# A change to a kernel

A Trainium2 kernel in raw Bass. Each change is traced through the code before it is run; then its result is given, and at the end why.

## The inputs

From the reference program:

~~~python
D_MODEL = 1024
BATCH = 1
SEQ = 512
DEPTH = 1
DEC_BATCH = 1
DEC_SEQ = 32
PAST_LEN = 256
CHUNK = 64
GMLP_CHUNK = 128
GMLP_GROUPS = 8
WIDTH_A = D_MODEL
GMLP_HEAD = WIDTH_A // GMLP_GROUPS
WIDTH_B = D_MODEL
CONV_WIDTH = 3
D_FF = ((8 * D_MODEL // 3 + 255) // 256) * 256
EPS = 1e-6
SPLITS = (WIDTH_A, WIDTH_A, WIDTH_B, WIDTH_B, WIDTH_B, D_MODEL, D_MODEL)
IN_COLS = sum(SPLITS)
SPLIT_IDX = tuple(int(i) for i in np.cumsum(SPLITS)[:-1])
kernel_name = "hybrid_gmlp_shortconv_streaming_step"
_drawn_inputs = setup_inputs
def setup_inputs(seed: int = 0) -> dict:
    key = jax.random.key(seed)
    ks = jax.random.split(key, 20)
    f32 = jnp.float32
    def nrm(k, shape, scale):
        return jax.random.normal(k, shape, f32) * scale
    return {
        "x_prompt": nrm(ks[0], (BATCH, SEQ, D_MODEL), 1.0),
        "x_sample": nrm(ks[1], (DEC_BATCH, DEC_SEQ, D_MODEL), 1.0),
        "state_conv": nrm(ks[2], (DEPTH, DEC_BATCH, CONV_WIDTH - 1, WIDTH_B), 1.0),
        "norm_mix": 1.0 + nrm(ks[3], (DEPTH, D_MODEL), 0.02),
        "w_in": nrm(ks[4], (DEPTH, D_MODEL, IN_COLS), D_MODEL ** -0.5),
        "gmlp_ln_g": 1.0 + nrm(ks[5], (DEPTH, WIDTH_A), 0.02),
        "gmlp_ln_b": nrm(ks[6], (DEPTH, WIDTH_A), 0.02),
        "w_s": nrm(ks[7], (DEPTH, GMLP_GROUPS, GMLP_CHUNK, GMLP_CHUNK), GMLP_CHUNK ** -0.5),
        "b_s": 1.0 + nrm(ks[8], (DEPTH, GMLP_GROUPS, GMLP_CHUNK), 0.02),
        "conv_w": nrm(ks[9], (DEPTH, CONV_WIDTH, WIDTH_B), CONV_WIDTH ** -0.5),
        "w_pa": nrm(ks[10], (DEPTH, WIDTH_A, D_MODEL), WIDTH_A ** -0.5),
        "w_pb": nrm(ks[11], (DEPTH, WIDTH_B, D_MODEL), WIDTH_B ** -0.5),
        "w_o": nrm(ks[12], (DEPTH, D_MODEL, D_MODEL), 0.5 * D_MODEL ** -0.5),
        "norm_ffn": 1.0 + nrm(ks[13], (DEPTH, D_MODEL), 0.02),
        "w_gate": nrm(ks[14], (DEPTH, D_MODEL, D_FF), D_MODEL ** -0.5),
        "w_up": nrm(ks[15], (DEPTH, D_MODEL, D_FF), D_MODEL ** -0.5),
        "w_down": nrm(ks[16], (DEPTH, D_FF, D_MODEL), 0.5 * D_FF ** -0.5),
        "norm_final": 1.0 + nrm(ks[17], (D_MODEL,), 0.02),
    }
def setup_inputs(seed=0):
    import zlib
    import numpy as np
    out = dict(_drawn_inputs(seed))
    spreads = {}
    factors = {'gmlp_ln_g': 20.011,
     'gmlp_ln_b': 20.207,
     'b_s': 21.651,
     'norm_ffn': 6.997,
     'norm_final': 23.437,
     'state_conv': 3.262}
    for name, (base, spread) in spreads.items():
        noise = np.random.default_rng([zlib.crc32(name.encode()), seed]).standard_normal(out[name].shape)
        drawn = base * np.exp(spread * noise) if base else spread * noise
        out[name] = __import__('jax').numpy.asarray(drawn.astype(out[name].dtype))
    for name, factor in factors.items():
        out[name] = (out[name] * factor).astype(out[name].dtype)
    return out
~~~

## The kernel

This version passes the check below. Parts that the changes do not touch are left out, as marked.

~~~python
from contextlib import ExitStack
import concourse.bass as bass
from concourse import mybir
F32 = mybir.dt.float32
F32R = mybir.dt.float32r
ALU = mybir.AluOpType
ACT = mybir.ActivationFunctionType
P = 128
EPS = 1e-6
PHASES = {
    "v": (1, 4, 2),
    "mix": (1, 4, 2),
# ... lines 13 to 38 left out
QUADS = tuple((kind, n) for n in range(4) for kind in "ChAB") + tuple(("G", n) for n in range(4))
KINDS = "BChAG"
MB_TURN = 6
PAIRS = (4, 4, 3)
# ... lines 43 to 51 left out
FFN = ffn_units()
# ... lines 53 to 83 left out
def trunk_kernel(nc, x_t, cols, w_in, w_quads, ln_g, ln_b, w_s, b_s, w_pa, w_pb, w_o, w_gate, w_up, w_down_quads, w_down_ends, w_down, norm_final,
                 y_prompt, y_sample, conv_prompt, conv_sample, v_sample):
    D = w_in.shape[1]
    NP, NS = y_prompt.shape[1], y_sample.shape[1]
    N = NP + NS
    HALF = N // 2
    KD = D // P
    NF2 = 2 * PAIRS[2]
# ... lines 92 to 103 left out
    ENDS = len(QUADS) + FFN.index(("down", 2, 0))
# ... lines 105 to 110 left out
    QG = len(QUADS)
    QE = QG + len(FFN)
# ... lines 113 to 115 left out
    with ctx:
# ... lines 117 to 181 left out
        y_sq, _ = sb("y_sq", [P, 2, N], at=at + 4 * D)
        y_sum, _ = sb("y_sum", [P, N], at=at + 4 * D + 8 * N)
# ... lines 184 to 224 left out
        tile_hi = (hf_hi[:, 3:6, KQ - 1, 0:2 * P], f_hi[:, 0:NF2, KE * P:QUAD])
        tile_lo = (hf_lo[:, 3:6, KQ - 1, 0:2 * P], f_lo[:, 0:NF2, KE * P:QUAD])
        assert NF2 <= 6 and P <= QUAD - KE * P and KE < KQ
# ... lines 228 to 233 left out
        ps_main = ctx.enter_context(nc.psum_tensor("ps_main", [P, 2, 2, 512], F32))
# ... lines 235 to 238 left out
        banks = ((ps_main[:, 0, 1, 0:HALF], ps_main[:, 1, 1, 0:HALF], ps_main[:, 0, 0, 0:HALF]),
                 (ps_t[:, 1, 0:HALF], ps_main[:, 1, 0, 0:HALF], ps_t[:, 0, 0:HALF]))
        firsts = (ps_main[:, 0, :, 0:HALF], ps_t[:, :, 0:HALF])
        def sem(name):
            return ctx.enter_context(nc.semaphore(name))
# ... lines 244 to 342 left out
        last_made = sem("last_made")
        y_turned = sem("y_turned")
        y_in_tok = sem("y_in_tok")
        ysq_done = sem("ysq_done")
        ysum_done = sem("ysum_done")
# ... lines 348 to 360 left out
        def width(q):
            return KE * P if q >= ENDS else QUAD
        def raw_quads(q, slot):
            return w_raw[:, slot, 0:4 * width(q)].rearrange("p (f n) -> p f n", f=4)
        def raw_count(q):
# ... lines 366 to 368 left out
            return ph["ffn"].loads(n // 2, n % 2) + (n % 2 if q >= ENDS else 0)
# ... lines 370 to 386 left out
        def tile_blocks(slot):
            return w_raw[:, slot, 0:NF2 * P]
# ... lines 389 to 397 left out
        def _(sp):
# ... lines 399 to 427 left out
            def load_tile(q, t):
                sp.wait_ge(raw_loaded[1], 16)
                sp.wait_ge(form_lo, NGROUP * q + FORM_AT[5])
                dst = tile_blocks(1).rearrange("p (k n) -> p k n", k=NF2)
                sp.dma_start(dst, row_blocks(w_down, slice(0, NF2 * P), t, P)).then_inc(raw_loaded[1], 16)
# ... lines 433 to 513 left out
            first_end = ENDS - QG
# ... lines 515 to 517 left out
            load_tile(ENDS - 1, KD - 2)
            load_end(first_end + 1)
            sp.wait_ge(form_used, NPROD * ENDS)
# ... lines 521 to 541 left out
        def _(pe):
            def product_half(p, j, s, i, h, blocks, x0, width, ready=None, order=None, opens=True, closes=True):
                pair = p.pair(s, i)
                out = ps_main[:, pair, h, 0:HALF]
# ... lines 546 to 564 left out
            def unit(p, j, s, x0, blocks=KD, ready=None, behind={}, order=None):
                pe.wait_ge(lo_ready, p.unit(j, s))
                for i in range(p.per_unit):
                    pair_free(p, j, s, i)
                    for h in p.halves(i):
                        product_half(p, j, s, i, h, blocks, x0, 2 * P if p.per_unit == 2 else P,
                                     ready if i == 0 and s == 0 else None, order)
                        if (i, h) in behind:
                            behind[i, h]()
# ... lines 574 to 589 left out
            def first_unit():
                def step(k, i, h):
# ... lines 592 to 595 left out
                    out = ps_main[:, i, h, 0:HALF]
# ... lines 597 to 623 left out
            def second_ready(k, h):
                if k == 0:
                    pe.wait_ge(second_lo, 1)
                elif k == KQ:
# ... lines 628 to 683 left out
            for s in range(4):
                unit(p, 0, s, XN, behind=others[s])
# ... lines 686 to 718 left out
            def seven(q, s, first=None, behind={}, bank_b=None, forms=x_forms, h_made=None):
                def there(x, k):
                    pe.wait_ge(xf_ready, NPROD * (first + k) + X_ORDER.index(x) + 1)
                def h_there(x, k):
                    if k == (KE if q >= ENDS else KQ) - 1:
                        pe.wait_ge(hf_ready, h_made + {A11: 2, A12: 2, A22: 2, S3: 3, S1: 3, S2: 4, S4: 5}[x])
                for f in range(NPROD):
# ... lines 726 to 738 left out
                        pe.wait_ge(part_copied, 4 * q + 4)
                    if f == 3 and q in ALONE:
                        pe.wait_ge(third_lo, ALONE.index(q) + 1)
                    else:
                        pe.wait_ge(form_lo, NGROUP * q + FORM_AT[f])
                    product(q, s, f, range(KE if q >= ENDS else KQ), forms, there if first is not None else h_there if h_made is not None else None)
                    if f in behind:
                        behind[f]()
            p = ph["quads"]
            pe.wait_ge(bias_ready, KD)
            pe.wait_ge(dve_out[0], p.taken[0])
            seven(0, 0, first=0, bank_b=p.taken[1], forms=xn_forms)
            for q in range(1, QG):
                seven(q, q % 2, forms=xn_forms)
            p = ph["mb"]
            pe.wait_ge(b_ready, KD)
            pe.wait_ge(*first_free(QG - 2))
            unit(p, 0, 0, B0, behind={(0, 1): lambda: pe.wait_ge(quad_out, 2 * QG)})
            unit(p, 0, 1, B0)
            unit(p, 1, 0, B0)
            unit(p, 1, 1, B0)
            p = ph["out"]
            def block_ready(k, h):
                pe.wait_ge(m_ready, k + 1)
            pe.wait_ge(lo_ready, p.unit(0, 0))
            pair_free(p, 0, 0, 0)
            for h in range(2):
                product_half(p, 0, 0, 0, h, KD, M0, 2 * P, block_ready, range(KD - 1), closes=False)
            for h in range(2):
                product_half(p, 0, 0, 0, h, KD, M0, 2 * P, block_ready, (KD - 1,), opens=False)
            pair_free(p, 0, 0, 1)
            for h in p.halves(1):
                product_half(p, 0, 0, 1, h, KD, M0, 2 * P)
            unit(p, 0, 1, M0)
            unit(p, 1, 0, M0)
            unit(p, 1, 1, M0)
            p = ph["ffn"]
            def norm_sums():
                pe.wait_ge(sum_done, KD + 1)
                for c in range(CH + 1):
                    last = pe.matmul(ps_g[0:ROWS[c], 1, HALF + c:HALF + c + 1], sq_sum[:, c * P:c * P + ROWS[c]],
                                     ones[:, 0:1], start=True, stop=True)
                last.then_inc(sums_turned, 1)
            pe.wait_ge(dve_out[0], p.taken[0])
            seven(QG, 0, first=KQ, behind={4: norm_sums}, bank_b=p.taken[1] - 1)
            seven(QG + 1, 1, behind={2: lambda: spread(r_diag, diag_ready, CH + 1, r_turned)}, bank_b=p.taken[1])
# ... lines 785 to 791 stand in the diff
                for kk in order:
                    k, i = divmod(kk, 2)
                    if t == 0 and k == KE - 1:
                        pe.wait_ge(hf_ready, 5 * (NPAIR - 1) + 2 - i)
                    if t == 0:
                        at = (slice(0, P), 3 + k, KQ - 1, slice(i * P, (i + 1) * P))
                        whi, wlo = hf_hi[at], hf_lo[at]
                    else:
                        at = (slice(0, P), kk, slice(KE * P, QUAD))
                        whi, wlo = f_hi[at], f_lo[at]
                    block = KQ * k + KQ - 1 if (i, h) == (0, 1) else KQ * ((A11, A12)[i] + (h if i else 0)) + k
                    xhi, xlo = hf_hi_flat[:, block, :], hf_lo_flat[:, block, :]
                    pe.matmul(out, whi, xhi, start=(opens and kk == order[0]), stop=False)
                    pe.matmul(out, whi, xlo, start=False, stop=False)
                    last = pe.matmul(out, wlo, xhi, start=False, stop=(closes and kk == order[-1]))
                    if kk in behind:
                        behind[kk]()
                if closes:
                    last.then_inc(tile_done, 1)
            def tile_ahead():
                pe.wait_ge(tile_split, 1)
                for h in range(2):
                    tile_half_products(0, ps_g[:, h, 0:HALF], h, range(NF2 - 2), closes=False)
# ... lines 815 to 821 stand in the diff
                        tile_ahead()
                    behind = {2: lambda: spread(r_diag, root_diag, CH + 1, root_turned)} if n == 4 else turns.get(n, {})
                    seven(QG + n, n % 2, behind=behind, forms=h_forms if kind == "down" else x_forms,
                          h_made=5 * (KQ * c + PAIRS[c] - 1) if kind == "down" and m == 0 else None)
            def turn_last(part):
                pe.wait_ge(y_in_tok, KD - 2)
                pe.wait_ge(last_made, part + 1)
                for c in LAST_CHUNKS[part]:
                    dst = ps_g[0:P, 0, c * P:(c + 1) * P] if c < CH else ps_g[0:NS, 1, 0:P]
                    last = pe.transpose(dst, resid[:, KD - 1, c * P:c * P + ROWS[c]], ident[:, :])
                last.then_inc(y_turned, 1)
            def rest_of_sums():
                pe.wait_ge(ysum_done, KD)
                for c in range(CH + 1):
                    last = pe.matmul(ps_main[0:ROWS[c], 0, 1, P + c:P + c + 1], y_sum[:, c * P:c * P + ROWS[c]], ones[:, 0:1],
                                     start=True, stop=True)
                last.then_inc(yrest_turned, 1)
            def last_sums(part):
                pe.wait_ge(ysq_done, KD + part)
                for c in LAST_CHUNKS[part]:
                    n = ROWS[c]
# ... lines 843 to 853 stand in the diff
        def _(act):
            def split_hi(p, j, s):
                slot = (s + 1) % 2
                act.wait_ge(raw_loaded[slot], 16 * p.loads(j, s + 1))
                wait(act, tile_half, 2 * p.tile(j, s))
                act.copy(w_hi[:, slot, :], w_raw[:, slot, :]).then_inc(hi_ready, 1)
            act.wait_ge(stats_set, 3)
            act.activation(root[:, 0:1], msq[:, 0:1], ACT.Sqrt).then_inc(root_done, 1)
            act.wait_ge(cols_loaded, 16)
            def take_x(k):
                act.wait_ge(x_loaded[k], 16)
                act.activation(act_hi[:, XN + k, :], resid[:, k, :], ACT.Copy,
                               scale=cols64[:, 8 * KD + k:8 * KD + k + 1]).then_inc(x_hi, 1)
            def first_unit(n):
                act.wait_ge(first_loaded[n], 16)
                at = slice(n * 4 * P, (n + 1) * 4 * P)
                act.copy(w_hi[:, 0, at], w_raw[:, 0, at]).then_inc(first_hi, 1)
            def squares(k):
                if k >= 4:
                    act.wait_ge(x_sq_added, max(k - 4, 1))
                act.activation(x_squared[k % 4], resid[:, k, :], ACT.Square).then_inc(x_sq_done, 1)
            p = ph["v"]
            def take_raw(t):
                act.wait_ge(tile_half, 2 * t + 2)
                act.copy(halves(gelu_v[:, t, :]), ps_main[:, t, :, 0:HALF]).then_inc(dve_out[t], 2)
            for k in range(KD):
                take_x(k)
                if k % 2 == 0:
                    first_unit(k // 2)
                if k >= 5:
                    squares(k - 5)
            def second_unit(n, loaded, done):
                act.wait_ge(loaded, 16)
                at = slice(n * UNIT // 2, (n + 1) * UNIT // 2)
                act.copy(w_hi[:, 1, at], w_raw[:, 1, at]).then_inc(done, 1)
            second_unit(0, second_loaded, second_hi)
            squares(3)
            second_unit(1, raw_loaded[1], hi_ready)
            take_raw(0)
            squares(4)
            squares(5)
            take_raw(1)
            squares(6)
            squares(7)
            split_hi(p, 0, 1)
            act.wait_ge(msq_done, 1)
# ... lines 900 to 923 left out
            def take_merge(p, j, s, dst, n):
                for i in range(2):
                    act.wait_ge(tile_half, 2 * p.tile(j, s, i) + 2)
                    act.copy(halves(dst[:, 2 * n + i, :]), ps_main[:, i, :, 0:HALF]).then_inc(dve_out[i], 2)
# ... lines 928 to 1121 left out
                else:
                    act.copy(hf_hi_flat[:, m:KQ * m + KQ:(KQ - 1) * (m + 1)], halves(up_sb[:, 0, :])).then_inc(hf_split, 1)
            def h_sums(n, m):
                act.wait_ge(hsum_made, 3 * n + 1)
                act.copy(hf_hi[:, S3:S1 + 1:2, m, :], halves(gate_sb[:, 0, :])).then_inc(hf_split, 1)
            def h_sum2(n, m):
                act.wait_ge(hsum_made, 3 * n + 2)
                act.copy(hf_hi[:, S2, m, :], up_sb[:, 0, HALF:N]).then_inc(hf_split, 1)
            def h_sum4(n, m):
                act.wait_ge(hsum_made, 3 * n + 3)
                act.copy(s4_hi[m][:], up_sb[:, 1, 0:HALF]).then_inc(hf_split, 1)
            def tile_high(t):
                act.wait_ge(raw_loaded[1], 16 * (raw_count(ENDS + 1) - 1 + 2 * t))
                act.copy(tile_hi[t], tile_form(t, tile_hi[t])).then_inc(tile_cast, 1)
            def y_squares(t):
                b = Y_ORDER[t]
                act.wait_ge(*block_made(b))
                if t >= 2:
                    act.wait_ge(ysum_done, t)
                act.activation(y_sq[:, t % 2, :], resid[:, b, :], ACT.Square).then_inc(ysq_done, 1)
            def load_root():
                act.activation(root[:, 0:1], msq[:, 0:1], ACT.Sqrt).then_inc(root_done, 1)
            def up_free(n, f):
                kind, c, m = FFN[n]
                pair = KQ * c + m
                if kind == "down" and m >= 2:
                    act.wait_ge(parts_taken, KQ * c + m - 1)
                elif kind == "down" and f == 2 and m == (c == 2):
                    act.wait_ge(hf_ready, 5 * min(KQ * (c + 1), NPAIR))
                elif kind == "up" and m == 0 and c:
                    act.wait_ge(parts_taken, KQ * c - 1)
                elif kind == "gate" and m == 1 and c:
                    act.wait_ge(parts_taken, KQ * c)
                elif kind == "up" and m and f == 2:
                    act.wait_ge(hf_ready, 5 * pair)
            def beside(n):
                kind, c, m = FFN[n]
                pair = KQ * c + m
                if n == 0:
                    return {4: root_of_squares}
                if n == 1:
                    return {3: lambda: silu(1, 1), 5: lambda: silu(2, 0)}
                if kind == "up" and pair == NPAIR - 1:
                    return {1: lambda: silu(2 * pair + 1, 1), 2: lambda: tile_high(0), 3: lambda: silu(2 * pair + 2, 0),
                            5: lambda: h_second(pair, m)}
                if kind == "up":
# ... lines 1168 to 1175 stand in the diff
                made = {0: lambda: h_second(pair - 1, k), 1: lambda: h_first(pair - 1, k), 3: lambda: h_sums(pair - 1, k),
                        4: lambda: h_sum2(pair - 1, k), 6: lambda: h_sum4(pair - 1, k)}
                if n == 2:
                    made[5] = root_diagonals
                return made
            def seven(n, others):
                p, q = ph["ffn"], QG + n
                j, s = divmod(n, 2)
                kind, c, m = FFN[n]
                for f in range(NPROD):
                    if n == 0 and f == 1:
                        copy_part(q, s, 4)
                    elif f in COPIED and n:
                        if f in (1, 2):
                            up_free(n, f)
                        copy_part(q, s, f)
                    else:
                        act.wait_ge(form_used, NPROD * q + f + 1)
                    if n == 1 and f == 0:
                        r_diagonals()
                    if n == 1 and f == 2:
                        take_r()
                    if n + 1 < len(FFN):
                        if f == 0:
                            act.wait_ge(raw_loaded[1 - s], 16 * raw_count(q + 1))
                        if f in GROUPS or f == 3 and q + 1 in ALONE:
                            form(q + 1, 1 - s, f)
                    if f in others:
                        others[f]()
            for n in range(len(FFN)):
                seven(n, beside(n))
                if QG + n + 1 == ENDS:
                    h_first(NPAIR - 1, KE - 1)
                    h_sums(NPAIR - 1, KE - 1)
# ... lines 1210 to 1216 stand in the diff
            def last_root(part):
                chunks = slice(LAST_CHUNKS[part][0], LAST_CHUNKS[part][-1] + 1)
                act.wait_ge(msq_done, 4 + part)
                act.activation(root[:, chunks], msq[:, chunks], ACT.Sqrt).then_inc(root_done, 1)
            def last_scale(part):
                c = ACT_Y[part]
                act.wait_ge(y_in_tok, KD + part)
                act.wait_ge(rstd_ready, part + 1)
                act.activation(y_tok[:, c, :], y_tok[:, c, :], ACT.Copy, scale=rstd[:, c:c + 1]).then_inc(y_ready_act, 1)
            last_squares(0)
            last_root(0)
            last_squares(1)
            last_scale(0)
            last_root(1)
            last_scale(1)
        @block.vector
        def _(dve):
            steps = [0]
            def link(ins):
                steps[0] += 1
                ins.then_inc(dve_step, 1)
                dve.wait_ge(dve_step, steps[0])
            def loop(j, first, before, count):
                steps[0] = before + count * (j - first)
            def inverse_root(norm, last=None):
                x, r, t = msq[:], rstd[:], newton[:]
                dve.wait_ge(root_done, norm)
                link(dve.reciprocal(r, root[:]))
                link(dve.tensor_tensor(t, x, r, ALU.mult))
                link(dve.scalar_tensor_tensor(t, t, -0.5, r, ALU.mult, ALU.mult))
                end = dve.scalar_tensor_tensor(r, t, 1.5, r, ALU.add, ALU.mult)
                if last is None:
                    link(end)
                else:
                    end.then_inc(last, 1)
            def split_lo(p, j, s):
                slot = (s + 1) % 2
                dve.wait_ge(hi_ready, p.unit(j, s + 1))
                dve.tensor_tensor(w_lo[:, slot, :], w_raw[:, slot, :], fbits(w_hi[:, slot, :]),
                                  ALU.subtract).then_inc(lo_ready, 1)
            def take_times_r(p, j, s, i, out, r):
                done(p, j, s, i)
                dve.tensor_tensor(halves(out), ps_main[:, i, :, 0:HALF], halves(r[:]),
                                  ALU.mult).then_inc(dve_out[i], 2)
            def psum_half(p, s, i, h, a=0, b=HALF):
                return ps_main[:, p.pair(s, i), h, a:b]
# ... lines 1263 to 1272 left out
            def add_x_squares(k):
                dve.wait_ge(x_sq_done, k + 1)
                if k == 1:
                    dve.tensor_tensor(r_x[:], x_squared[0], x_squared[1], ALU.add).then_inc(x_sq_added, 1)
                else:
                    dve.wait_ge(x_sq_added, k - 1)
                    dve.tensor_tensor(r_x[:], r_x[:], x_squared[k % 4], ALU.add).then_inc(x_sq_added, 1)
# ... lines 1280 to 1285 left out
            def take_raw(t):
                s, i = divmod(t, 2)
                done(p, 0, s, i)
                dve.tensor_copy(halves(gelu_v[:, t, :]), ps_main[:, i, :, 0:HALF]).then_inc(dve_out[i], 2)
# ... lines 1290 to 1303 left out
            dve.tensor_scalar(msq_x[:, 0:NP], ps_t[:, 0, :], 1.0 / D, EPS, ALU.mult, ALU.add)
            dve.tensor_scalar(msq_x[:, NP:N], ps_t[:, 1, 0:NS], 1.0 / D, EPS, ALU.mult, ALU.add).then_inc(msq_done, 1)
# ... lines 1306 to 1311 left out
            dve.scalar_tensor_tensor(r_x[:], newton_x[:], 1.5, r_x[:], ALU.add, ALU.mult).then_inc(rx_ready, 1)
# ... lines 1313 to 1364 left out
            dve.tensor_scalar(msq[:], meanvar[:, :, 1], EPS, None, ALU.add).then_inc(msq_done, 1)
# ... lines 1366 to 1371 left out
            def sample_rows():
# ... lines 1373 to 1376 left out
                dve.tensor_tensor(v_out[:], v_out[:], lnb_rows[:], ALU.add).then_inc(v_rows, 1)
            def add_bias():
                dve.wait_ge(ws_summed, 1)
                for g in range(KD):
                    dve.scalar_tensor_tensor(bs_all[:, g, :], ps_blocks[0][:, g, :], cols64[:, 7 * KD + g:7 * KD + g + 1],
                                             bs_all[:, g, :], ALU.mult, ALU.add).then_inc(bias_ready, 1)
# ... lines 1383 to 1392 left out
            def gate_u(g):
# ... lines 1394 to 1396 left out
                dve.scalar_tensor_tensor(prod_u[:, 0:NP].rearrange("p (c n) -> p c n", c=CH),
                                         ps_g[:, 0, :].rearrange("p (c n) -> p c n", c=CH), col(6, g),
                                         bias.rearrange("p (a n) -> p a n", a=1).to_broadcast((P, CH, P)),
                                         ALU.mult, ALU.add)
                dve.scalar_tensor_tensor(prod_u[:, NP:N], ps_g[:, 1, 0:NS], col(6, g), bias[:, 0:NS],
                                         ALU.mult, ALU.add).then_inc(gate_out, 1)
# ... lines 1403 to 1428 left out
            def sums_of_b(q, s, n, early=False):
                raw, w = raw_quads(q, s), slice(0, width(q))
                if n == 0:
                    wait(dve, form_lo, NGROUP * q - 2 if early else NGROUP * q)
                    dve.tensor_tensor(w_sums[:, 0:2, w], raw[:, B11:B11 + 2, :], raw[:, B12:B12 + 2, :],
                                      ALU.add).then_inc(w_summed, 1)
                else:
                    dve.wait_ge(w_summed, 3 * q + n)
                    dve.tensor_tensor(w_sums[:, n + 1, w], w_sums[:, 0 if n == 1 else 2, w], raw[:, B22 if n == 1 else B21, :],
                                      ALU.add).then_inc(w_summed, 1)
# ... lines 1439 to 1514 left out
            def quad_unit(q, out, behind={}):
                p = ph["quads"]
                j, s = divmod(q, 2)
                def others(n):
                    if n in behind:
                        behind[n]()
# ... lines 1521 to 1554 left out
            def other_taps(n, i):
                m, y = 2 * n + i, conv[:, i, :]
                dve.wait_ge(tap_made, 2 * n + 2 - i)
                link(dve.scalar_tensor_tensor(y, xc[:, 1:1 + CV], col(3, m), y, ALU.mult, ALU.add))
                dve.scalar_tensor_tensor(y, xc[:, 2:2 + CV], col(4, m), y, ALU.mult, ALU.add).then_inc(conv_made, 1)
# ... lines 1560 to 1600 left out
            def merge(n, i):
# ... lines 1602 to 1604 left out
                dve.tensor_tensor(halves(x), halves(x), ps_main[:, i, :, 0:HALF], ALU.mult).then_inc(dve_out[i], 2)
                dve.wait_ge(dve_out[i], p.out_before(n // 2, n % 2, i) + 2)
                dve.tensor_tensor(x, x, m_a[:, m, :], ALU.add).then_inc(m_sum, 1)
# ... lines 1608 to 1620 left out
            def add_out(n, i, h):
# ... lines 1622 to 1625 left out
                dve.tensor_tensor(x, x, psum_half(p, s, i, h), ALU.add).then_inc(dve_out[i], 1)
# ... lines 1627 to 1629 left out
            def add_squares(n, i):
                dve.wait_ge(sq_done, 2 * n + i + 1)
                dve.wait_ge(sum_done, 2 * n + i + 1)
                dve.tensor_tensor(sq_sum[:], sq_sum[:], squared[:, i, :], ALU.add).then_inc(sum_done, 1)
# ... lines 1634 to 1669 left out
            def norm_of_x():
                dve.wait_ge(sums_turned, 1)
                sums = ps_g[:, 1, HALF:HALF + CH + 1]
                dve.tensor_scalar(msq[:, 0:CH], sums[:, 0:CH], 1.0 / D, EPS, ALU.mult, ALU.add)
                dve.tensor_scalar(msq[0:NS, CH:CH + 1], sums[0:NS, CH:CH + 1], 1.0 / D, EPS,
                                  ALU.mult, ALU.add).then_inc(msq_done, 1)
# ... lines 1676 to 1732 left out
            def down_bank(n):
# ... lines 1734 to 1736 left out
                dve.tensor_tensor(x, x, firsts[q % 2], ALU.add).then_inc(firsts_taken, 1)
            def last_of(n):
# ... lines 1739 to 1741 left out
                elif kind == "up":
                    end_up(KQ * c + m, QG + n - 1)
                elif kind == "down":
# ... lines 1745 to 1752 left out
            def gate(n):
# ... lines 1754 to 1769 left out
                elif split:
# ... lines 1771 to 1790 left out
            def up(n):
# ... lines 1792 to 1808 left out
                if q + 1 == ENDS:
                    tile_low(0)
                next_form(n, 4)
                if q + 1 == ENDS:
# ... lines 1813 to 1815 left out
                if n == 1:
                    dve.tensor_tensor(newton[:], msq[:], rstd[:], ALU.mult).then_inc(root_made, 1)
            def end_of_pairs(n):
                pair = NPAIR - 1
                low_second(pair)
                end_up(pair, QG + n)
                h_first_sums(pair)
                next_form(n, 5)
                low_first(pair)
                h_sum2(pair)
                low_sums(pair)
                h_sum4(pair)
                low_sum2(pair)
                low_sum4(pair)
            def tile_low(t):
                dve.wait_ge(tile_cast, t + 1)
                dve.tensor_tensor(tile_lo[t], tile_form(t, tile_lo[t]), fbits(tile_hi[t]), ALU.subtract).then_inc(tile_split, 1)
            def take_tile():
                for h in range(2):
                    x = resid[:, KD - 2, h * HALF:(h + 1) * HALF]
                    dve.wait_ge(tile_done, h + 1)
                    dve.tensor_tensor(x, x, ps_g[:, h, 0:HALF], ALU.add).then_inc(tile_taken, 1)
            def take_y(t):
                cols = slice(P * Y_ORDER[t], P * (Y_ORDER[t] + 1))
                src = ps_t if Y_ORDER[t] == KD - 4 else ps_g
                dve.wait_ge(y_turned, t + 1)
                if t == 0:
                    dve.wait_ge(gf_loaded, 16)
                gf = gf_all[:, cols]
                dve.tensor_tensor(y_tok[:, 0:CH, cols], src[:, 0, :].rearrange("p (c n) -> p c n", c=CH),
                                  gf.rearrange("p (a n) -> p a n", a=1).to_broadcast((P, CH, P)), ALU.mult)
                dve.tensor_tensor(y_tok[0:NS, CH, cols], src[0:NS, 1, 0:P], gf[0:NS], ALU.mult).then_inc(y_in_tok, 1)
            def down(n):
                q, (_, c, m) = QG + n, FFN[n]
                s = n % 2
                more = q + 1 < QE
                form(q, s, 6)
                if q == ENDS:
                    take_tile()
                else:
                    last_of(n)
                if more:
                    next_sums(n, 0)
                    next_form(n, 0)
                    next_sums(n, 1)
                    next_sums(n, 2)
# ... lines 1862 to 1867 stand in the diff
                    dve.tensor_tensor(x[:, :, 0:NP], x[:, :, 0:NP],
                                      ps_g[:, 0, :].rearrange("p (a n) -> p a n", a=1).to_broadcast((P, 2, NP)), ALU.mult)
                    dve.tensor_tensor(x[:, :, NP:N], x[:, :, NP:N],
                                      ps_g[:, 1, 0:NS].rearrange("p (a n) -> p a n", a=1).to_broadcast((P, 2, NS)),
                                      ALU.mult).then_inc(resid_scaled, 1)
                cross, third, rest = parts[s]
# ... lines 1874 to 1881 stand in the diff
                    next_form(n, 4)
                dve.wait_ge(resid_scaled, min(KQ * c + m + 1, KQ))
                dve.wait_ge(quad_out, 2 * q + 2)
                both = parts_0[:, 1:3, :] if s == 0 else halves(up_sb[:, 1, :])
                dve.tensor_tensor(halves(x[:, 1, :]), halves(x[:, 1, :]), both, ALU.add).then_inc(parts_taken, 1)
                if more:
                    next_form(n, 5)
                if q == ENDS:
                    take_y(0)
                elif q == ENDS + 1:
                    take_y(2)
                elif q == ENDS + 2:
                    tile_low(1)
                    take_y(4)
            for n, (kind, _, _) in enumerate(FFN):
                if kind == "gate":
                    gate(n)
                elif kind == "up":
                    up(n)
                else:
# ... lines 1902 to 1907 stand in the diff
                dve.tensor_tensor(x, x, ps_main[:, 1, part, 0:HALF], ALU.add).then_inc(last_made, 1)
            def take_last_y(part):
                dve.wait_ge(y_turned, KD + part)
                gf = gf_all[:, D - P:D]
                n = 2 * P
                dst, src = y_tok[:, 2 * part:2 * part + 2, D - P:D], ps_g[:, 0, n * part:n * (part + 1)]
                last = dve.tensor_tensor(dst, src.rearrange("p (c n) -> p c n", c=2),
                                         gf.rearrange("p (a n) -> p a n", a=1).to_broadcast((P, 2, P)), ALU.mult)
                if part:
                    last = dve.tensor_tensor(y_tok[0:NS, CH, D - P:D], ps_g[0:NS, 1, 0:P], gf[0:NS], ALU.mult)
                last.then_inc(y_in_tok, 1)
            def last_norm(part):
                chunks = LAST_CHUNKS[part]
                full = slice(chunks[0], min(chunks[-1] + 1, CH))
                dve.wait_ge(ysums_turned, part + 1)
                sums = ps_main[:, 0, part, :]
                last = dve.scalar_tensor_tensor(msq[:, full], sums[:, full], 1.0 / D, msq_rest[:, full], ALU.mult, ALU.add)
                if part:
                    last = dve.scalar_tensor_tensor(msq[0:NS, CH:CH + 1], sums[0:NS, CH:CH + 1], 1.0 / D,
                                                    msq_rest[0:NS, CH:CH + 1], ALU.mult, ALU.add)
                last.then_inc(msq_done, 1)
                cols = slice(chunks[0], chunks[-1] + 1)
                x, r, t = msq[:, cols], rstd[:, cols], newton[:, cols]
                dve.wait_ge(root_done, 6 + part)
                link(dve.reciprocal(r, root[:, cols]))
                link(dve.tensor_tensor(t, x, r, ALU.mult))
                link(dve.scalar_tensor_tensor(t, t, -0.5, r, ALU.mult, ALU.mult))
                dve.scalar_tensor_tensor(r, t, 1.5, r, ALU.add, ALU.mult).then_inc(rstd_ready, 1)
            def last_scale(part):
                dve.wait_ge(rstd_ready, part + 1)
                dve.wait_ge(y_in_tok, KD + part)
                for c in LAST_CHUNKS[part]:
                    if c not in ACT_Y:
                        n = ROWS[c]
                        for cols in (slice(0, D // 2), slice(D // 2, D)) if c == 2 else (slice(0, D),):
# ... lines 1943 to 1958 stand in the diff
            last_scale(1)
        @block.gpsimd
        def _(pool):
            pool.memset(msq[:], 1.0).then_inc(stats_set, 1)
            pool.memset(root[:], 1.0).then_inc(stats_set, 1)
            pool.memset(rstd[:], 1.0).then_inc(stats_set, 1)
            pool.memset(ident[:], 0.0).then_inc(zero_set, 1)
            pool.memset(ones[:], 1.0).then_inc(consts_ready, 1)
            pool.wait_ge(zero_set, 1)
            pool.affine_select(out=ident[:], in_=ident[:], compare_op=ALU.not_equal, fill=1.0, base=0,
                               pattern=[[-1, P]], channel_multiplier=1).then_inc(consts_ready, 1)
            pool.memset(meanvar[:], 1.0).then_inc(pads_ready, 1)
            pool.memset(xc[:, 0:2], 0.0).then_inc(pads_ready, 1)
            pool.memset(tok[:, CH, :], 0.0).then_inc(pads_ready, 1)
            pool.wait_ge(ws_loaded, 16)
            pool.affine_select(out=ws_t[:], in_=ws_t[:], compare_op=ALU.is_ge, fill=0.0, base=0,
                               pattern=[[0, KD], [1, P]], channel_multiplier=-1).then_inc(ws_ready, 1)
            p = ph["out"]
            pool.wait_ge(m_ready, KD)
# ... lines 1978 to 1984 stand in the diff
def quadrants(w):
    f = w.shape[2]
    q = w[0].reshape(2, 4, P, f // (2 * P), 2, P).transpose(3, 2, 0, 4, 1, 5)
    q = q[:, :, [0, 0, 1, 1], [0, 1, 1, 0]]
    return q.reshape(f // (2 * P), P, 8 * 2 * P)
def down_quadrants(w):
    d = w.shape[2]
    q = w[0, :2 * d].reshape(2, 4, 2, P, d // (2 * P), 2, P).transpose(0, 4, 3, 2, 5, 1, 6)
    q = q[:, :, :, [0, 0, 1, 1], [0, 1, 1, 0]]
    return q.reshape(2 * d // (2 * P), P, 8 * 2 * P)
def end_quadrants(w):
    d = w.shape[2]
    q = w[0, 2 * d:, :6 * P].reshape(3, 2, P, 3, 2, P).transpose(3, 2, 1, 4, 0, 5)
    q = q[:, :, [0, 0, 1, 1], [0, 1, 1, 0]]
    return q.reshape(3, P, 4 * 3 * P)
def paired_columns(w):
    d = w.shape[1]
    return w.reshape(1, d, 2, 4, P).transpose(0, 1, 3, 2, 4).reshape(1, d, d)
def columns(*vectors):
    return [v.reshape(-1, P).T for v in vectors]
def kernel(**inputs):
    import numpy as _np
    import concourse.bacc as _bacc
    from concourse import mybir as _mybir
    from concourse.bass_utils import run_bass_kernel_spmd as _run
    g = {n: _np.asarray(a) for n, a in inputs.items()}
    xp, xs, st = (g[n].shape for n in ("x_prompt", "x_sample", "state_conv"))
    n, d = xp[1] + xs[1], xp[2]
    arrays = {
        "x_t": _np.concatenate([g["x_prompt"][0], g["x_sample"][0]]).T.reshape(d // P, P, n),
        "cols": _np.concatenate(columns(g["state_conv"][0, 0, 0], g["state_conv"][0, 0, 1], g["conv_w"][0], g["norm_ffn"][0],
                                        g["gmlp_ln_g"][0], g["gmlp_ln_b"][0], g["norm_mix"][0]), axis=1),
        "w_in": g["w_in"], "w_quads": quadrants(g["w_in"][:, :, 2 * d:]), "ln_g": g["gmlp_ln_g"], "ln_b": g["gmlp_ln_b"],
        "w_s": g["w_s"][0].transpose(2, 0, 1).reshape(P, -1), "b_s": g["b_s"],
        "w_pa": g["w_pa"], "w_pb": g["w_pb"], "w_o": paired_columns(g["w_o"]),
        "w_gate": quadrants(g["w_gate"]), "w_up": quadrants(g["w_up"]),
        "w_down_quads": down_quadrants(g["w_down"]), "w_down_ends": end_quadrants(g["w_down"]), "w_down": g["w_down"][:, 2 * d:],
        "norm_final": g["norm_final"],
    }
    arrays = {f"in_{name}_dram": _np.ascontiguousarray(a) for name, a in arrays.items()}
    nc = _bacc.Bacc("TRN2", target_bir_lowering=False, num_devices=1)
    args = [nc.dram_tensor(name, a.shape, _mybir.dt.from_np(a.dtype), kind="ExternalInput").ap()
            for name, a in arrays.items()]
    outs = [xp, xs, (P, 2 * d // P), (P, 2 * d // P), (st[0],) + tuple(xs)]
    for i, shape in enumerate(outs):
# ... lines 2030 to 2036 left out
~~~

## The check

Each version is built for the chip and then run in the instruction-level simulator with its race detector on. The run must end, and the outputs must be finite and agree with the reference within bounds. A version can fail by a data race, a semaphore race, a deadlock, NaN or inf, wrong values, a read of memory that it has not written, or a refusal by the build. The simulator fills memory that was never written with NaN and refuses most reads of bytes that still belong to an earlier tile. The race detector takes semaphore waits and drains, with what follows from them, as order. Queue order serves between TensorE's matmuls and transposes, except in the row-tile case below; on another engine it does not order a compute instruction's write after an earlier compute instruction's read, whatever the distance. It also counts as data races, when nothing orders them, two engines on one PSUM bank and 32-partition quadrant, reads included; two matmuls from different row tiles of one tiling mode into one bank and quadrant; and two Pool instructions in which different Q7 cores both read or both write the same 16 partitions, the cores being counted from each operand's start partition. A wait on an engine's compute instruction covers its earlier compute instructions. Most reads of SBUF or PSUM bytes last written under another tensor's name are refused, padding included.

## Change 1, to the kernel above

~~~diff
--- before.py
+++ after.py
@@ -785,7 +785,7 @@
             def turn_y(t):
                 b = Y_ORDER[t]
                 pe.wait_ge(*block_made(b))
-                if t:
+                if 0 < t < KD - 2:
                     pe.wait_ge(y_in_tok, t)
                 turn_tokens(ps_t if b == KD - 4 else ps_g, resid[:, b, :]).then_inc(y_turned, 1)
             def tile_half_products(t, out, h, order, opens=True, closes=True, behind={}):
@@ -815,7 +815,7 @@
                 for h in range(2):
                     tile_half_products(0, ps_g[:, h, 0:HALF], h, (NF2 - 1, NF2 - 2), opens=False)
             turns = {ENDS - QG: {3: lambda: turn_y(0)}, ENDS - QG + 1: {2: lambda: turn_y(1), 6: lambda: turn_y(2)},
-                     ENDS - QG + 2: {3: lambda: turn_y(3), 5: lambda: turn_y(4), 6: lambda: turn_y(5)}}
+                     ENDS - QG + 2: {2: lambda: turn_y(3), 5: lambda: turn_y(4), 6: lambda: turn_y(5)}}
             for n, (kind, c, m) in enumerate(FFN):
                 if n >= 2:
                     if QG + n == ENDS:
@@ -843,11 +843,14 @@
                     last = pe.matmul(ps_main[0:n, 0, part, c:c + 1], y_sq[:, 1, c * P:c * P + n], ones[:, 0:1],
                                      start=True, stop=True)
                 last.then_inc(ysums_turned, 1)
+            def last_rows():
+                rest_of_sums()
+                last_sums(0)
             pe.wait_ge(tile_split, 2)
-            tile_half_products(1, ps_main[:, 1, 0, 0:HALF], 0, range(NF2), behind={3: lambda: turn_y(6)})
+            tile_half_products(1, ps_main[:, 1, 0, 0:HALF], 0, range(NF2), behind={2: lambda: turn_y(6)})
             pe.wait_ge(quad_out, 2 * QE)
             tile_half_products(1, ps_main[:, 1, 1, 0:HALF], 1, range(NF2),
-                               behind={1: lambda: turn_last(0), 2: rest_of_sums, 3: lambda: last_sums(0)})
+                               behind={3: lambda: turn_last(0), 4: last_rows})
             turn_last(1)
             last_sums(1)
         @block.scalar
@@ -1168,8 +1171,8 @@
                     return {1: lambda: silu(2 * pair + 1, 1), 3: lambda: silu(2 * pair + 2, 0)}
                 if kind == "down" and c == 2:
                     return ({2: load_root, 4: lambda: y_squares(0)}, {0: lambda: y_squares(1), 3: lambda: y_squares(2)},
-                            {0: lambda: y_squares(3), 4: lambda: y_squares(4), 5: lambda: tile_high(1),
-                             6: lambda: y_squares(5)})[m]
+                            {0: lambda: y_squares(3), 3: lambda: y_squares(4), 4: lambda: tile_high(1),
+                             5: lambda: y_squares(5)})[m]
                 if kind == "down":
                     return {}
                 k = (pair - 1) % KQ
@@ -1210,7 +1213,7 @@
                     h_sum2(NPAIR - 1, KE - 1)
                     h_sum4(NPAIR - 1, KE - 1)
             y_squares(KD - 2)
-            act.wait_ge(ysum_done, KD - 1)
+            act.wait_ge(ysum_done, KD - 2)
             def last_squares(part):
                 act.wait_ge(last_made, part + 1)
                 act.activation(y_sq[:, 1, LAST[part]], resid[:, KD - 1, LAST[part]], ACT.Square).then_inc(ysq_done, 1)
@@ -1862,6 +1865,8 @@
                     next_form(n, 2)
                 if q == ENDS + 1:
                     take_y(1)
+                elif q == ENDS + 2:
+                    take_y(3)
                 x = resid[:, 2 * m:2 * m + 2, :]
                 if c == 0:
                     dve.wait_ge(root_turned, 1)
@@ -1874,8 +1879,6 @@
                 dve.wait_ge(form_used, NPROD * q + 4)
                 dve.wait_ge(part_copied, 4 * q + 3)
                 dve.tensor_tensor(third, third, banks[s][BANK_B], ALU.subtract).then_inc(quad_out, 1)
-                if not more:
-                    take_y(3)
                 dve.wait_ge(part_copied, 4 * q + 4)
                 dve.tensor_tensor(rest, rest, cross, ALU.subtract).then_inc(quad_out, 1)
                 if more:
@@ -1902,6 +1905,7 @@
                     down(n)
             down_bank(len(FFN) - 1)
             take_y(5)
+            take_y(6)
             def take_last_x(part):
                 x = resid[:, KD - 1, LAST[part]]
                 dve.wait_ge(tile_done, 3 + part)
@@ -1943,16 +1947,18 @@
                             dve.tensor_scalar(y_tok[0:n, c, cols], y_tok[0:n, c, cols], rstd[0:n, c:c + 1], None,
                                               ALU.mult).then_inc(y_ready, 1)
             take_last_x(0)
-            take_y(6)
+            dve.wait_ge(ysq_done, KD - 1)
+            dve.wait_ge(ysum_done, KD - 1)
+            dve.tensor_tensor(y_sum[:], y_sum[:], y_sq[:, 0, :], ALU.add).then_inc(ysum_done, 1)
+            take_last_y(0)
             link(dve.tensor_scalar(msq_rest[:], msq[:], EPS, None, ALU.mult))
             dve.wait_ge(yrest_turned, 1)
             rest = ps_main[:, 0, 1, P:P + CH + 1]
             dve.scalar_tensor_tensor(msq_rest[:, 0:CH], rest[:, 0:CH], 1.0 / D, msq_rest[:, 0:CH], ALU.mult, ALU.add)
             link(dve.scalar_tensor_tensor(msq_rest[0:NS, CH:CH + 1], rest[0:NS, CH:CH + 1], 1.0 / D, msq_rest[0:NS, CH:CH + 1],
                                           ALU.mult, ALU.add))
-            take_last_y(0)
+            take_last_x(1)
             last_norm(0)
-            take_last_x(1)
             last_scale(0)
             take_last_y(1)
             last_norm(1)
@@ -1978,7 +1984,7 @@
             pool.memset(sq_sum[:], 0.0).then_inc(sum_done, 1)
             pool.wait_ge(form_used, NPROD * ENDS)
             pool.memset(y_sum[:], 0.0).then_inc(ysum_done, 1)
-            for t in range(KD - 1):
+            for t in range(KD - 2):
                 pool.wait_ge(ysq_done, t + 1)
                 pool.wait_ge(ysum_done, t + 1)
                 pool.tensor_tensor(y_sum[:], y_sum[:], y_sq[:, t % 2, :], ALU.add).then_inc(ysum_done, 1)
~~~

### Trace

1. Hunks in order.
 - `turn_y`: the wait on `y_in_tok` is dropped for t = 6 (KD = 8). It touches ps_t or ps_g.
 - `turns`: turn_y(3) moves from f=3 to f=2 of unit ENDS+2.
 - PE tail: turn_y(6) moves to kk=2, turn_last(0) to kk=3, and rest_of_sums plus last_sums(0) to kk=4.
 - ACT `beside`: in the last unit y_squares(4), tile_high(1) and y_squares(5) each move one product earlier, to f=3, 4, 5.
 - ACT tail: the wait on `ysum_done` before the last squares goes from KD-1 = 7 to KD-2 = 6.
 - DVE `down`: take_y(3) moves earlier in unit ENDS+2.
 - DVE tail: take_y(6) comes before take_last_x(0). The last add into y_sum is now on DVE. take_last_y(0) and take_last_x(1) move earlier.
 - Pool: the add loop shrinks from t = 0..6 to t = 0..5.

2. `if 0 < t < KD - 2`: can turn_y(6) overwrite a ps_g bank that DVE still reads? Before the change, take_y(6) stood after take_last_x(0), while turn_last(0) wrote ps_g after only `y_in_tok >= KD - 2` and `last_made >= 1`. Neither covered take_y(6), so in a passing kernel t=6 has to be the ps_t block (`b == KD - 4`, block 4). PAIRS puts 33 units in FFN, so the last has n=32 and q=52, s=0, with `firsts[0]` = ps_main[:, 0]. The ps_t banks belong to s=1, unit 51. The definition of block_made is left out. Block 4 is x[:, 0] of m=2, completed by `firsts_taken` in down_bank(32), which follows every DVE read for unit 51. That closes ps_t.

3. turn_y(3) at f=2 and take_y(3) before the third part: can DVE and PE wait on each other? PE at f=2 needs forms built during unit 51, `y_in_tok >= 3` from the end of down(51), and a block that down(51) or last_of in down(52) supplies. DVE reaches take_y(3) only after last_of. Unit ENDS+1 pairs turn_y(1) at f=2 with take_y(1) in the same place. The bank waits of `seven` are partly left out, but take_y(3) precedes only quad_out and parts_taken of its own unit, and nothing printed makes f=0..2 wait for those. No cycle appears.

4. y_squares(5) at f=5: if its block is block 5, it waits for parts_taken of unit 52, so does that need a later ACT copy? parts_taken needs `quad_out >= 2q+2`, and that needs `part_copied >= 4q+4`. COPIED is not printed, yet PE's own `pe.wait_ge(part_copied, 4*q + 4)` stands in front of a product of the same unit. The fourth copy is thus of a product no later than 5, and ACT's copy at f runs before `others[f]`. DVE then needs no later ACT instruction for parts_taken. tile_high(1) at f=4 precedes it too, so tile_low(1) and take_y(4) can proceed. No deadlock here.

5. Counts of ysum_done. The Pool memset gives 1, and adds t=0..5 bring it to 2..7. DVE waits `ysq_done >= 7` and `ysum_done >= 7`, adds y_sq[:, 0, :] (t=6 is slot 0) and brings it to 8. rest_of_sums waits KD = 8, so it sees all seven squares. DVE's increment comes after its wait for 7, so increments 7 and 8 are ordered. The accumulation is complete.

6. Reuse of the y_sq slots. y_squares(t) writes slot t % 2 after `ysum_done >= t`, meaning adds 0..t-2 are done. For t=2 the value 2 means add 0 is done. For t=5 the value 5 means adds 0..3, which frees slot 1. For t=6 the value 6 means adds 0..4, which frees slot 0. Those hold.

7. Next writer of slot 1: `act.activation(y_sq[:, 1, LAST[part]], ...)` in last_squares(0). The previous data in slot 1 are square 5, read by Pool's `pool.tensor_tensor(y_sum[:], y_sum[:], y_sq[:, t % 2, :], ALU.add)` at t=5, whose completion is ysum_done = 7. ACT now waits only for `KD - 2` = 6, which is the completion of add 4. It adds nothing to the same wait inside y_squares(6). Does something else order add 5 before this write?

8. The other wait is `act.wait_ge(last_made, 1)`, from take_last_x(0) on DVE. Tracing back: DVE runs down_bank(32), take_y(5), take_y(6), take_last_x(0), and only then `dve.wait_ge(ysum_done, KD - 1)`. take_last_x(0) itself waits for `tile_done >= 3`, from PE's first half of tile 1. PE up to there waits among others on tile_split, forms, part_copied, block_made and y_in_tok. Its first wait on ysum_done is in last_rows at kk=4 of the second half, later than that tile_done. The take_y calls wait only for y_turned. down_bank's first lines are left out, but a DVE wait there for add 5 would be unrelated to its work on `firsts`, and nothing printed suggests it.

9. Could the chain from ACT's squares do it? Pool starts add 5 after `ysq_done >= 6` and `ysum_done >= 6`. Its start follows square 5, but ACT learns nothing of its end. The Trainium skill's architecture page describes the engines as independent processors, synchronised only through semaphores. ACT and Pool are different queues, so add 5 may still be reading slot 1 while ACT overwrites its LAST[0] columns. Add 5 reads the whole slot, so the bytes overlap. With the old value 7 the write was ordered; now it is a write unordered against an earlier read.

10. Part 1 of the same write: last_squares(1) waits `last_made >= 2`, and take_last_x(1) stands after DVE's wait for ysum_done 7, so it is ordered. Only part 0 is exposed.

11. Remaining PSUM uses. rest_of_sums writes ps_main[:, 0, 1], and last_sums(1) writes the same bank. last_sums(1) follows ysq_done 9, hence last_made 2, hence take_last_x(1), which now follows DVE's reads of `rest`. take_last_y(0) reads ps_g bank 0 and precedes take_last_x(1), so turn_last(1), behind last_made 2, is ordered after that read. PE's kk=4 wait for 8 is met by DVE's add, which needs only tile_done 3, already given. No cycle and no bank conflict arise there.

12. Operands of the new DVE add: y_sum and y_sq[:, 0, :] are full-partition SBUF tensors written under those names, and both start at partition 0. Legal.

13. Weighing: the reordered tail is consistent in counts, banks and progress. The one fault is the lowered `act.wait_ge(ysum_done, KD - 2)`, which frees slot 1 before Pool's add 5 is known to have read it. Order is taken from semaphore waits, so the missing edge exists on every schedule, whether or not the values come out right. The forecast is a data race on y_sq between Pool's read and ACT's last_squares(0).

Verdict before the run: it fails with a data race (chance of passing: 5 in 100).

### Result

The version failed with a data race.

~~~text
RaceCondition: Single-core race (core 0)
WRITE(y_sq_89) without proper synchronization with prior op READ(y_sq_89) which is Pool instruction #23, but this WRITE is only synchronized with Pool instructions through #22.
Prior Instruction I-12050 :  PL TensorTensor wait:S[ysum_done]>=6 out=[dt.float32@y_sum_90_set:[[544, 128], [1, 544]]] in=[dt.float32@y_sum_90_set:[[544, 128], [1, 544]], dt.float32@y_sq_89_set+544:[[1088, 128], [1, 544]]] op=AluOpType.add  update:S[ysum_done]++1
Current Instruction I-9599 : ACT Activation wait:S[last_made]>=1 out=[dt.float32@y_sq_89_set+544:[[1088, 128], [1, 272]]] in=[dt.float32@resid_54_set+3808:[[4352, 128], [1, 272]], 0, 1, 0] func=ActivationFunctionType.Square  update:S[ysq_done]++1
~~~

## Trying a fix

Step 7 found this fault: Pool #23, waiting `ysum_done` >= 6, is add 5 reading slot 1 (+544); I-9599 is `last_squares(0)`, synchronized only through #22, add 4. ACT needs count 7, add 5's completion, so the lowered `KD - 2` itself goes back.

~~~diff
--- before.py
+++ after.py
@@ -1214,5 +1214,5 @@
                     h_sum4(NPAIR - 1, KE - 1)
             y_squares(KD - 2)
-            act.wait_ge(ysum_done, KD - 2)
+            act.wait_ge(ysum_done, KD - 1)
             def last_squares(part):
                 act.wait_ge(last_made, part + 1)
~~~

Count 7 is Pool's add 5, so ACT writes slot 1 only after its read. Pool needs only square 5 for it, issued earlier, so no cycle arises. DVE raises the count to 8 after its own wait for 7, so that increment is ordered too. The moved add in slot 0 has no later writer. The remaining risk is a second fault in the reordered tail or in left-out lines; the trace's counts and bank orders speak against one. Chance of passing: 90 in 100.

The patched version passed the check.

The run confirms the cause and the forecast in the simulator; the patched version was not run on a chip. The patch cures the race and gives up only the lowered wait, one line of the change. "Pool needs only square 5 for it" is false: add 5 also has `pool.wait_ge(ysum_done, t + 1)`, so it needs add 4 too. No cycle follows from that.

## Why change 1 failed

The deciding rule is the check's: between two engines only waits, drains and what follows from them give order. Before the change, ACT's wait for `KD - 1` protected the slot. The Trainium skill's architecture page calls unsynchronised concurrent access a real hazard, so a chip could sum wrong squares into `y_sum`; whether the timing on a chip exposes it was not tested.

The trace in hindsight. The trace's forecast was right; step 7 decided it, with 8 and 9 ruling out another order. Two steps are false in wording. Step 11 says that DVE's add "needs only tile_done 3": it also waits for `ysq_done` 7 and `ysum_done` 7, behind `take_y(6)`'s `y_turned` 7. Step 3 says that take_y(3) "precedes only quad_out and parts_taken": `tile_low(1)`'s `tile_split` and `take_y(4)`'s `y_in_tok` also follow it in that unit. Neither changes the finding.

Steps 2, 3, 4 and 8 lean on left-out lines (`block_made`, `COPIED`, parts of PE's `seven`, the start of `down_bank`). The patched version passes with the rest of the change in place, which settles in the simulator the doubts about deadlock, PSUM reuse and the count of 8.

To carry over. When the last add of a double-buffered sum moves to another engine and a wait is lowered by one, count which remaining add last reads the slot about to be rewritten; this wait, or another that leads to the write as for `last_squares(1)`, must cover that add's end, not merely the count that let the previous write start.
